# A change to a kernel

A Trainium2 kernel in raw Bass. Each change is traced through the code before it is run; then its result is given, and at the end why.

## The inputs

From the reference program:

~~~python
D_MODEL = 1024
BATCH = 1
SEQ = 256
DEPTH = 1
HEAD_DIM = 64
GRID_W = 64
NA_HEADS = 8
NA_WIN_ROWS = 8
NA_WIN_COLS = 16
NA_QCOL_BLOCK = 16
NA_KCOL_BLOCK = NA_QCOL_BLOCK + NA_WIN_COLS
DIL_CONFIGS = ((128, 1), (512, 4), (2048, 16))
DIL_HEADS_PER_GROUP = 4
DIL_N_GROUPS = len(DIL_CONFIGS)
DIL_QBLOCK = 64
ROT_DIM = HEAD_DIM // 4
ROPE_THETA = 500000.0
NA_WIDTH = NA_HEADS * HEAD_DIM
DIL_WIDTH = DIL_N_GROUPS * DIL_HEADS_PER_GROUP * HEAD_DIM
DIL_OUT_WIDTH = DIL_HEADS_PER_GROUP * HEAD_DIM
IN_WIDTH = 3 * NA_WIDTH + 3 * DIL_WIDTH + 2 * D_MODEL
PEER_HEADS = 8
PEER_NKEYS = 128
PEER_NEXPERTS = PEER_NKEYS * PEER_NKEYS
PEER_QDIM = 256
PEER_TOPK = 16
PEER_CHUNK = 256
PLE_DIM = 256
RMS_EPS = 1e-6
CHUNK = 64
Q_BLOCK = 128
MIX_WIDTH = D_MODEL
POOL_WIDTH = MIX_WIDTH // 2
POOL_WINDOWS = (2, 4, 8, 16)
POOL_GROUPS = len(POOL_WINDOWS)
POOL_GROUP_DIM = POOL_WIDTH // POOL_GROUPS
ATTN_WIDTH = MIX_WIDTH - POOL_WIDTH
DIFF_HEAD_DIM = 64
D_FF = 2816
EPS = 1e-6
def setup_inputs(seed=0):
    out = dict(first_inputs(seed))
    for name, value in second_inputs(seed + 1).items():
        if name != "x":
            out[name + "_2"] = value
    return out
def setup_inputs(seed=0):
    import zlib
    import numpy as np
    out = dict(_drawn_inputs(seed))
    spreads = {}
    factors = {'qk_norm_na': 3.072,
     'qk_norm_dil': 3.832,
     'norm_ple': 5.058,
     'lambda_q1_2': 2.919,
     'conv_b_2': 5.147,
     'pool_scale_2': 2.752,
     'attn_norm_g_2': 3.005,
     'norm_ffn_g_2': 3.534}
    for name, (base, spread) in spreads.items():
        noise = np.random.default_rng([zlib.crc32(name.encode()), seed]).standard_normal(out[name].shape)
        drawn = base * np.exp(spread * noise) if base else spread * noise
        out[name] = jnp.asarray(drawn.astype(out[name].dtype))
    for name, factor in factors.items():
        out[name] = (out[name] * factor).astype(out[name].dtype)
    return out
~~~

## The kernel

This version passes the check below. Parts that the changes do not touch are left out, as marked.

~~~python
import math
from contextlib import ExitStack
import numpy as np
import concourse.bass as bass
from concourse import mybir
T = 256
# ... lines 7 to 16 stand in the diff
for _n, _w in (("nmix", 8), ("nffn", 8), ("nple", 8), ("nmix2", 8), ("nffn2", 8), ("nfin", 8),
               ("qna", 1), ("kna", 1), ("qdil", 1), ("kdil", 1), ("psc", 4), ("ang", 4),
# ... lines 19 to 24 left out
for _n, _w in (("ident", 128), ("iota", 128), ("blk", 2), ("o1024", 1), ("o128", 1), ("one", 1),
# ... lines 26 to 42 left out
DENSE = (("w_in", 8, 46), ("wbna", 4, 8), ("wbdil", 2, 8), ("wout", 8, 8), ("wq", 8, 16),
         ("wple", 2, 8), ("wpg", 8, 8), ("w_in2", 8, 16), ("wo2", 8, 8), ("wup", 8, 44), ("wdn", 22, 8))
SLOT0 = {}
_at = 0
for _n, _k, _m in DENSE:
# ... lines 48 to 106 stand in the diff
        self.dry = True
    def sem(self, name):
# ... lines 109 to 111 left out
    def up(self, name, *keys, by=1):
        self.n[name] = self.n.get(name, 0) + by
        for k in keys:
            self.value[k] = (name, self.n[name])
        return self.sem(name), by
    def at(self, *key):
        if self.dry and key not in self.value:
            return None, 0
        name, n = self.value[key]
        return self.sem(name), n
# ... lines 122 to 124 left out
    def then_inc(self, *a):
        return self
# ... lines 127 to 134 left out
    def wait_ge(self, sem, v):
        if v > 0 and self.seen.get(id(sem), 0) < v:
            self.seen[id(sem)] = v
            self.e.wait_ge(sem, v)
def build(nc, A):
# ... lines 140 to 146 left out
    AX = mybir.AxisListType.X
# ... lines 148 to 150 left out
    with ctx:
        K = Count(lambda name: ctx.enter_context(nc.semaphore(name)))
        up, at, place = K.up, K.at, K.place
        class Arena:
            def __init__(self):
                self.ctx = ExitStack()
            def take(self, name, w, dt=f32):
                return self.ctx.enter_context(nc.sbuf_tensor(name, [128, w], dt))[:, :]
            def close(self):
                self.ctx.close()
        top_ = Arena()
# ... lines 162 to 173 stand in the diff
        HS = HSt.rearrange("p (s c t) -> p s c t", s=2, c=8)
        ao = Arena()
# ... lines 176 to 178 left out
        ar = Arena()
# ... lines 180 to 197 left out
        ar.close()
        ar = Arena()
        mrf = ar.take("mrf", 2048).rearrange("p (c t) -> p c t", c=8)
        mrg = ar.take("mrg", 4096, f32r).rearrange("p (s c t) -> p s c t", s=2, c=8)
        mrm = [ar.take(f"mrm{i}", 256) for i in range(3)]
# ... lines 203 to 215 stand in the diff
        Ssc = ar.take("Ssc", 4096).rearrange("p (a c n) -> p a c n", a=2, c=16)
        top = ar.take("top", 512).rearrange("p (a c n) -> p a c n", a=2, c=16)
        ixu = ar.take("ixu", 512).bitcast(u32).rearrange("p (a c n) -> p a c n", a=2, c=16)
        ixf = ar.take("ixf", 512).rearrange("p (a c n) -> p a c n", a=2, c=16)
        cand = qpc[:, 0:1792].rearrange("p (a h n) -> p a h n", a=2, h=8)
        scv = ar.take("scv", 256).rearrange("p (a h n) -> p a h n", a=2, h=8)
        posu = ar.take("posu", 256).bitcast(u32).rearrange("p (a h n) -> p a h n", a=2, h=8)
        abu = ar.take("abu", 1024).bitcast(u32).rearrange("p (b a h n) -> p b a h n", b=4, a=2, h=8)
        abf = ar.take("abf", 1024).rearrange("p (b a h n) -> p b a h n", b=4, a=2, h=8)
        far = ar.take("far", 256).rearrange("p (a h n) -> p a h n", a=2, h=8)
# ... lines 226 to 266 stand in the diff
        ar.close()
        ex.close()
        ar = Arena()
        actT = ar.take("actT", 44 * 256, f32r).rearrange("p (s c t) -> p s c t", s=2, c=22)
        ub = [ar.take(f"ub{i}", 512) for i in range(3)]
        ar.close()
        def bank(i, w=512):
            return PS[:, 512 * i:512 * i + w]
        def psum(*key):
            return bank(place.get(key, 0))
        def col(name, i=0, w=1):
            return CL[:, COLS[name][0] + i:COLS[name][0] + i + w]
        def con(name):
            return CC[:, C0[name][0]:C0[name][0] + C0[name][1]]
        def raw(n):
            return RAW[:, (n % NRAW) * 1024:(n % NRAW + 1) * 1024]
        def spl(n):
            at_ = (n % NSPL) * 2048
            return SPL[:, at_:at_ + 1024], SPL[:, at_ + 1024:at_ + 2048]
# ... lines 286 to 292 stand in the diff
        def run(gen):
            for _ in gen:
                pass
        def walk(cur, nch, kch, split, evac, half=False):
# ... lines 297 to 317 left out
        def sp_program(e):
# ... lines 319 to 324 left out
            def issue(n):
                kind, j = order[n]
# ... lines 327 to 333 stand in the diff
                    e.dma_start(bias, A["nab"]).then_inc(*up("nab", ("nab",), by=16))
                if n == SLOT0["wq"] + NSPL + NRAW:
# ... lines 336 to 351 stand in the diff
            e.dma_start(A["out"], HFt).then_inc(*up("out", ("out",), by=16))
            e.wait_ge(*at("out"))
        def pe_program(e):
            w = Once(e)
            used, turn, cur = {7: None}, {}, [0, 0]
            def take(ring, *key):
                banks = RINGS[ring]
                i = turn.get(ring, 0)
                turn[ring] = i + 1
                b = banks[i % len(banks)]
                if b in used:
                    w.wait_ge(*at("ev", *used[b]))
                used[b], place[key] = key, b
                return bank(b)
            def mm(out, l, r, start=True, stop=True, skip=False):
                return e.matmul(out, l, r, start=start, stop=stop, skip_group_check=skip)
# ... lines 368 to 472 left out
            pv = None
            def weighted(tag, i, n, values):
                nonlocal pv
                if i % 2 == 0:
                    pv = take("pv", tag, i // 2)
# ... lines 478 to 541 left out
            for n in range(17):
                next(gq, None)
                if n % 4 == 0 and n:
                    for a in range(2):
                        ps = take("scr", "sc", n // 4 - 1, a)
                        w.wait_ge(*at("keys"))
                        for j in range(4):
                            c = 4 * (n // 4 - 1) + j
                            w.wait_ge(*at("ev", "q", c))
                            t = mm(ps[:, j * 128:j * 128 + 128], qp[:, c, a * 128:a * 128 + 128], keysT[:, c % 2, :])
                        t.then_inc(*up("pe_key", ("full", "sc", n // 4 - 1, a)))
            acc_open = False
# ... lines 554 to 560 stand in the diff
                    t.then_inc(*up("pe_expert", ("used", cur[0]), ("full", "u", i)))
                    cur[0] += 1
                elif what == "turn":
                    for a in range(2):
                        ps = take("scr", "t3", a)
                        w.wait_ge(*at("selected"))
                        for b in range(3):
# ... lines 568 to 581 stand in the diff
                    if not acc_open:
# ... lines 583 to 588 stand in the diff
                    for c in range(8):
                        t = mm3(bank((0, 1, 4, 7)[c // 2])[:, (c % 2) * 256:(c % 2) * 256 + 256],
                                (hi[:, c, :], lo[:, c, :]), (s[:, 0:256], s[:, 256:512]),
                                i == 0 and c % 2 == 0, i == NE - 1 and c % 2 == 1, True)
                    t.then_inc(*up("pe_expert", ("used", cur[0]), ("v", i)))
                    cur[0] += 1
            for b in (0, 1, 4):
                used[b] = ("acc",)
# ... lines 597 to 601 left out
            for c in range(8):
                ps = take("scr", "rp", c)
                w.wait_ge(*at("ev", "qk2", c))
                mm(ps[:, 0:256], con("permr"), qk2[:, c, :]).then_inc(*up("pe_rotate", ("full", "rp", c)))
# ... lines 606 to 675 left out
        def act_program(e):
            w = Once(e)
            cur = [0, 0]
            def split(n):
                if n >= NSLOT:
                    return
                w.wait_ge(*at("raw", n))
                if n >= NSPL:
                    w.wait_ge(*at("used", n - NSPL))
                e.activation(spl(n)[0], raw(n), ACT.Copy).then_inc(*up("act_high", ("hi", n)))
# ... lines 686 to 691 left out
            def norm(j, split_=True):
# ... lines 693 to 698 left out
                if split_:
                    for c in range(8):
                        w.wait_ge(*at("hn", j, c))
                        if j:
                            w.wait_ge(*at("used", cur[0] - 1))
                        e.activation(HS[:, 0, c, :], HF[:, c, :], ACT.Copy).then_inc(*up("act_norm", ("hhi", j, c)))
            def copy_of(tag, dst, *key):
                w.wait_ge(*at("full", tag, *key[:1]))
                e.activation(dst, psum(tag, *key)[:, 0:256], ACT.Copy).then_inc(*up("act_copy", ("ev", tag, *key)))
            warm(ACT.Sqrt)
            for c in range(0, 8, 2):
                w.wait_ge(*at("x", c // 2))
                e.activation(HF[:, c, :], XT[:, c, :], ACT.Square).then_inc(*up("act_square", ("sq", 0, c)))
            split(0)
# ... lines 713 to 719 stand in the diff
                    w.wait_ge(*at("qksum", i - 3))
# ... lines 721 to 728 left out
            e.activation(lm[:, 2:4], psum("lam")[:, 0:2], ACT.Exp).then_inc(*up("act_copy", ("ev", "lam")))
            def softmax(tag, i, width, base):
# ... lines 731 to 735 left out
                t.then_inc(*up("act_exp", ("exp", tag, i)))
# ... lines 737 to 787 left out
            for n in range(17):
                next(gq, None)
                if n % 4 == 0 and n:
                    for a in range(2):
                        c4 = n // 4 - 1
                        w.wait_ge(*at("full", "sc", c4, a))
                        e.activation(Ssc[:, a, 4 * c4:4 * c4 + 4, :],
                                     psum("sc", c4, a).rearrange("p (c n) -> p c n", c=4),
                                     ACT.Copy).then_inc(*up("act_copy", ("ev", "sc", c4, a)))
            for what, i in peer_steps():
                if what == "u":
# ... lines 799 to 823 stand in the diff
                w.wait_ge(*at("apart", NE - 1))
                e.activation(pw[:, n, :], psum("ple", n)[:, 0:256], ACT.Copy).then_inc(*up("act_copy", ("ev", "ple", n)))
# ... lines 826 to 831 left out
            def pgate(n):
                w.wait_ge(*at("full", "pg", n))
                e.activation(pg[:, n, :], psum("pg", n)[:, 0:256], ACT.Sigmoid).then_inc(*up("act_copy", ("ev", "pg", n)))
# ... lines 835 to 894 left out
            def up_evac(n):
                f = n // 2
                uv = ub[f % 3].rearrange("p (j t) -> p j t", j=2)
                pv = psum("up", f).rearrange("p (j t) -> p j t", j=2)
# ... lines 899 to 914 left out
        def dve_program(e):
            w = Once(e)
            cur = [0, 0]
            def split(n):
                if n < NSLOT and low_on_dve(n):
                    hi, lo = spl(n)
                    w.wait_ge(*at("hi", n))
                    e.tensor_tensor(lo, raw(n), hi.bitcast(f32), ALU.subtract).then_inc(*up("dve_low", ("lo", n)))
            def low_of(hi, lo, x, *keys):
                return e.tensor_tensor(lo, x, hi.bitcast(f32), ALU.subtract).then_inc(*up("dve_part", *keys))
            def parts(hi, lo, x, *keys):
                e.tensor_copy(hi, x).then_inc(*up("dve_part", ("phi", *keys[0])))
                w.wait_ge(*at("phi", *keys[0]))
                return low_of(hi, lo, x, *keys)
# ... lines 929 to 942 left out
            def low(j, c):
                w.wait_ge(*at("hhi", j, c))
                e.tensor_tensor(HS[:, 1, c, :], HF[:, c, :], HS[:, 0, c, :].bitcast(f32),
                                ALU.subtract).then_inc(*up("dve_norm", ("hlo", j, c)))
            e.memset(SM[:, 62:63], 0.0).then_inc(*up("dve_set", ("zero",)))
            e.memset(SM[:, 63:64], RMS_EPS).then_inc(*up("dve_set", ("eps",)))
            for c in range(1, 8, 2):
                w.wait_ge(*at("x", c // 2))
                e.tensor_tensor(HF[:, c, :], XT[:, c, :], XT[:, c, :], ALU.mult).then_inc(*up("dve_norm", ("sq", 0, c)))
            split(0)
# ... lines 953 to 959 stand in the diff
                    e.tensor_copy(dst[:, n, :], psum(tag, n)[:, 0:256]).then_inc(*up("dve_qk", ("ev", tag, n)))
                return f
            def stats(tag, lo, hi, last, *keys):
                w.wait_ge(*at("qksum", last))
                e.tensor_scalar(ms[:, :, lo:hi], ssq[:, :, lo:hi], RMS_EPS, None, ALU.add).then_inc(
                    *up("dve_qk", ("ms", tag), *keys))
                w.wait_ge(*at("sd", tag))
                e.reciprocal(rsq[:, :, lo:hi], sd[:, :, lo:hi]).then_inc(*up("dve_qk", ("rsq", tag)))
# ... lines 968 to 970 left out
            def qk_scale(tag, dst, nq, n, gq, gk):
                w.wait_ge(*at("full", tag, "T"))
                e.tensor_copy(rsT[0:2 * n, :], psum(tag, "T")[0:2 * n, 0:256]).then_inc(*up("dve_qk", ("ev", tag, "T")))
# ... lines 974 to 1074 left out
            def residual(tag, j):
                def f(n):
                    w.wait_ge(*at("full", tag, n))
                    e.tensor_tensor(XT[:, n, :], XT[:, n, :], psum(tag, n)[:, 0:256],
                                    ALU.add).then_inc(*up("dve_x", ("xt", j, n), ("ev", tag, n)))
# ... lines 1080 to 1085 left out
            def top16(tag, probs):
                p = [(tag, i) for i in range(len(probs))]
                for k, (v, vt, it) in zip(p, probs):
                    e.max(vt[:, 0:8], v).then_inc(*up("dve_top", ("first", k)))
                for k, (v, vt, it) in zip(p, probs):
                    w.wait_ge(*at("first", k))
# ... lines 1092 to 1096 left out
                    w.wait_ge(*at("less", k))
                    e.max(vt[:, 8:16], v).then_inc(*up("dve_top", ("second", k)))
# ... lines 1099 to 1140 stand in the diff
                    e.tensor_tensor(cv, tv[:, :, 0, 0:4].unsqueeze(3).to_broadcast([128, 8, 4, 16]),
                                    tv[:, :, 1, :].unsqueeze(2).to_broadcast([128, 8, 4, 16]),
                                    ALU.add).then_inc(*up("dve_pick", ("cand0", a)))
                    cv = cand[:, a, :, 64:112].rearrange("p h (i j) -> p h i j", i=12)
# ... lines 1145 to 1250 stand in the diff
            for c in range(4):
                w.wait_ge(*at("v", NE - 1))
                e.tensor_tensor(XT[:, 2 * c:2 * c + 2, :], XT[:, 2 * c:2 * c + 2, :],
                                bank((0, 1, 4, 7)[c]).rearrange("p (j t) -> p j t", j=2), ALU.add).then_inc(
                    *up("dve_x", ("xt2", c), *[("ev", "acc"), ("bank7", 2)] * (c == 3)))
            def ple_square(n):
                w.wait_ge(*at("xt2", n // 2))
                e.tensor_tensor(HF[:, n, :], XT[:, n, :], XT[:, n, :], ALU.mult).then_inc(*up("dve_norm", ("sq", 2, n)))
# ... lines 1259 to 1269 left out
            e.tensor_scalar(ang, posf, con("invf"), None, ALU.mult).then_inc(*up("dve_angle", ("ang",)))
# ... lines 1271 to 1392 left out
            def up_evac(n):
                f = n // 2
                uv = ub[f % 3].rearrange("p (j t) -> p j t", j=2)
                pv = psum("up", f).rearrange("p (j t) -> p j t", j=2)
                w.wait_ge(*at("conv0", f))
                for j in range(2):
# ... lines 1399 to 1402 left out
                    e.scalar_tensor_tensor(uv[:, j, 2:256], pv[:, j, 0:254], col("cw0", c), uv[:, j, 2:256], ALU.mult,
                                           ALU.add).then_inc(*up("dve_conv", ("conv", f, j), *[("ev", "up", f)] * j))
                w.wait_ge(*at("silu", f))
                w.wait_ge(*at("conv", f, 1))
                e.tensor_tensor(uv[:, 0, :], uv[:, 0, :], uv[:, 1, :], ALU.mult).then_inc(*up("dve_conv", ("gated", f)))
# ... lines 1408 to 1412 left out
        def pool_program(e):
            w = Once(e)
            cur = [0, 0]
            def split(n):
                if n < NSLOT and not low_on_dve(n):
                    hi, lo = spl(n)
                    w.wait_ge(*at("hi", n))
                    e.tensor_tensor(lo, raw(n), hi.bitcast(f32), ALU.subtract).then_inc(*up("pool_low", ("lo", n)))
            def norm(j):
                for c in range(1, 8, 2):
# ... lines 1423 to 1429 stand in the diff
            w.wait_ge(*at("nab"))
            for h in range(8):
                for a in range(2):
                    e.tensor_tensor(bias4[:, h, a, :], bias4[:, h, a, :], c1v["mna"],
                                    ALU.add).then_inc(*up("pool_bias", ("biased",)))
# ... lines 1435 to 1444 left out
            for c in range(12):
                if c:
                    cosine(c - 1)
                if c % 2 == 1:
                    next(fill)
# ... lines 1450 to 1452 left out
            run(walk(cur, 8, 2, split, nothing))
# ... lines 1454 to 1473 stand in the diff
            norm(3)
# ... lines 1475 to 1536 left out
def _blocks(w, order=None, wide=()):
# ... lines 1538 to 1610 left out
    up = f("w_up_2")[0]
# ... lines 1612 to 1663 left out
~~~

## The check

Each version is built for the chip and then run in the instruction-level simulator with its race detector on. The run must end, and the outputs must be finite and agree with the reference within bounds. A version can fail by a data race, a semaphore race, a deadlock, NaN or inf, wrong values, a read of memory that it has not written, or a refusal by the build. The simulator fills memory that was never written with NaN and refuses most reads of bytes that still belong to an earlier tile.

## Change 1, to the kernel above

~~~diff
--- before.py
+++ after.py
@@ -7,10 +7,10 @@
 NEG = -1.0e30
 ROT_D = 16
 NE = 128
-STASH = 28
-QUART = 32
-NRAW = 5
-NSPL = 4
+NRAW = 4
+NSPL = 3
+ROUTED = 46
+BESIDE = 50
 RMS_EPS = 1e-6
 COLS = {}
 _at = 0
@@ -48,59 +48,54 @@
     SLOT0[_n] = _at
     _at += _k * _m // 8
 NDENSE = _at
-def expert_order():
-    order = [("U", u) for u in range(STASH)]
-    for v in range(NE):
-        order.append(("V", v))
-        if v + STASH < NE:
-            order.append(("U", v + STASH))
-    return order
 def load_order():
     order = [("D", i) for i in range(SLOT0["wple"])]
-    order += expert_order()
+    order += [("U", u) for u in range(NE)] + [("V", v) for v in range(NE)]
     order += [("D", i) for i in range(SLOT0["wple"], NDENSE)]
     return order
 NSLOT = len(load_order())
-SHARED = SLOT0["wple"] + STASH + 2 * (NE - STASH) + NSPL
-ROUTE = [0, 0, 0, 0, 4, 4, 4, 4, 2, 4, 4, 4, 4, 2, 2, 4, 4, 4, 4, 4, 5, 2, 6]
+EXPERT = SLOT0["wple"]
+AFTER = EXPERT + 2 * NE
 def low_on_dve(n):
-    return n % 2 == 1 and (n < 4 or n >= SHARED)
+    if EXPERT + ROUTED + 2 <= n < AFTER + NSPL:
+        return True
+    return n % 2 == 1 and (n < 4 or n >= AFTER)
 def peer_steps():
-    u, credit = 0, 0.0
-    for k, cost in enumerate(ROUTE):
-        yield "route", k
-        credit += cost
-        while credit >= 4 and u < STASH - 4:
-            credit -= 4
+    u = 0
+    while u < ROUTED:
+        yield "u", u
+        u += 1
+    yield "turn", 0
+    for m in range(T // 4):
+        yield "g", m
+        while (u - ROUTED) * (T // 4) < (m + 1) * BESIDE:
             yield "u", u
             u += 1
-    yield "turn", 0
-    beside = u
-    for n in range(32):
-        yield "g", n
-        while u < STASH and (STASH - u) * 32 >= (31 - n) * (STASH - beside):
-            yield "u", u
-            u += 1
-    ahead, credit, g, built = 0, 0.0, 32, 1
+    while u < NE:
+        yield "u", u
+        u += 1
+    ahead = 0
     for j in range(NE):
-        if j % QUART == 0 and j + QUART < NE:
-            credit, end = 0.0, 32 * (j // QUART + 2)
-        while ahead < min(j + 3, NE) and ahead // QUART < built:
+        while ahead < min(j + 4, NE):
             yield "a", ahead
             ahead += 1
-            if ahead == NE:
-                yield "late", 0
+        if j == NE // 2:
+            yield "late", 0
         yield "v", j
-        credit += 32 / 28
-        while credit >= 1:
-            credit -= 1
-            if g < min(end, 128):
-                yield "g", g
-                g += 1
-                built = g // 32
-        if j + STASH < NE:
-            yield "u", u
-            u += 1
+def gates_before(u):
+    n = 0
+    for what, i in peer_steps():
+        if what == "g":
+            n += 1
+        elif what == "u" and i == u:
+            return n
+def slots_before(m):
+    n = 0
+    for what, i in peer_steps():
+        if what == "u":
+            n += 1
+        elif what == "g" and i == m:
+            return n
 class Count:
     def __init__(self, make):
         self.make, self.sems, self.n, self.value, self.place = make, {}, {}, {}, {}
@@ -162,12 +157,18 @@
         RAW = top_.take("RAW", NRAW * 1024)
         SPL = top_.take("SPL", NSPL * 2048, f32r)
         XTt = top_.take("XT", 2048)
-        HFt = top_.take("HF", 2048)
         HSt = top_.take("HS", 4096, f32r)
         CC = top_.take("CC", NC0)
         CL = top_.take("CL", NCOL)
         SM = top_.take("SM", 64)
         RS = top_.take("RS", 256)
+        ar = Arena()
+        HFt = ar.take("HF", 2048)
+        ar.close()
+        ar = Arena()
+        oh = [ar.take(f"oh{i}", 1024).rearrange("p (b j n) -> p b j n", b=2, j=4) for i in range(2)]
+        ar.close()
+        asp = [top_.take(f"asp{i}", 512, f32r) for i in range(4)]
         PS = ctx.enter_context(nc.psum_tensor("PS", [128, 4096], f32))
         XT = XTt.rearrange("p (c t) -> p c t", c=8)
         HF = HFt.rearrange("p (c t) -> p c t", c=8)
@@ -203,13 +204,12 @@
         ar.close()
         ao.close()
         ex = Arena()
-        GS = ex.take("GS", STASH * 256)
-        T3 = ex.take("T3", 5 * 256, bf16)
-        IOB = ex.take("IOB", 1024, bf16)
-        PLr = ex.take("PLr", 1024, f32r)
-        T3v = T3.rearrange("p (b t) -> p b t", b=5)
-        iota8 = IOB.rearrange("p (i j) -> p i j", j=8)
+        T3f = ex.take("T3f", 768).rearrange("p (b t) -> p b t", b=3)
         ar = Arena()
+        GB = ar.take("GB", NE * 256).rearrange("p (i t) -> p i t", t=256)
+        ar.close()
+        ar = Arena()
+        ar.take("first", 58 * 256)
         keysT = ar.take("keysT", 256).rearrange("p (a n) -> p a n", a=2)
         qpc = ar.take("qpc", 4096)
         qp = qpc.rearrange("p (c t) -> p c t", c=16)
@@ -226,41 +226,35 @@
         eqs = [ar.take(f"eqs{i}", 2048).rearrange("p (h k j) -> p h k j", h=8, k=16) for i in range(2)]
         sel = ar.take("sel", 768).rearrange("p (b a n) -> p b a n", b=3, a=2)
         ssum = ar.take("ssum", 32).rearrange("p (b a h) -> p b a h", b=2, a=2)
-        eq0 = eqs[0].rearrange("p h k j -> p (h k j)")
-        T3f = eq0[:, 0:768].rearrange("p (b t) -> p b t", b=3)
-        rest = eq0[:, 768:1280].rearrange("p (b t) -> p b t", b=2)
         ar.close()
         ar = Arena()
-        G = ar.take("G", 64 * 256).rearrange("p (i t) -> p i t", t=256)
-        oh = [ar.take(f"oh{i}", 1024 + 24 * QUART, bf16) for i in range(3)]
-        asp = [ar.take(f"asp{i}", 512, f32r) for i in range(4)]
-        ar.close()
-        pF = GS[:, 0:512]
+        pF = ar.take("pF", 512)
+        PLr = ar.take("PLr", 1024, f32r)
         pS = PLr.rearrange("p (s c t) -> p s c t", s=2, c=2)
-        pw = GS[:, 2048:4096].rearrange("p (c t) -> p c t", c=8)
-        ar = Arena()
         c2 = ar.take("c2", NC2)
         posi = ar.take("posi", 256).bitcast(i32)
-        pg = ar.take("pg", 2048).rearrange("p (c t) -> p c t", c=8)
+        poolw = ar.take("poolw", 512).rearrange("p (g n) -> p g n", g=4)
         posf = ar.take("posf", 256)
         ang = ar.take("ang", 256)
         kq = ar.take("kq", 256)
         cosr = ar.take("cosr", 256)
         sinr = ar.take("sinr", 256)
+        LATE = 20
+        pw = ar.take("pw", 2048).rearrange("p (c t) -> p c t", c=8)
+        pg = ar.take("pg", 2048).rearrange("p (c t) -> p c t", c=8)
         pT_ = ar.take("pT", 1024).rearrange("p (c t) -> p c t", c=4)
         qk2 = ar.take("qk2", 2048).rearrange("p (c t) -> p c t", c=8)
         v2 = ar.take("v2", 1024).rearrange("p (a n) -> p a n", a=2)
         mxf = [ar.take(f"mxf{i}", 256) for i in range(3)]
         mixT = ar.take("mixT", 4096, f32r).rearrange("p (s c t) -> p s c t", s=2, c=8)
-        poolw = ar.take("poolw", 512).rearrange("p (g n) -> p g n", g=4)
         wab = [ar.take(f"wab{i}", 256) for i in range(2)]
         wcd = [ar.take(f"wcd{i}", 256) for i in range(2)]
         dT = ar.take("dT", 1024).rearrange("p (c t) -> p c t", c=4)
         rm = [ar.take(f"rm{i}", 256) for i in range(2)]
         sb2 = [ar.take(f"sb2_{i}", 768) for i in range(4)]
         sb3 = [ar.take(f"sb3_{i}", 384) for i in range(2)]
-        osb = GS[:, 4096:5120].rearrange("p (c t) -> p c t", c=4)
-        osq = [GS[:, 5120 + 256 * i:5376 + 256 * i] for i in range(3)]
+        osb = ar.take("osb", 1024).rearrange("p (c t) -> p c t", c=4)
+        osq = [ar.take(f"osq{i}", 256) for i in range(3)]
         sst = ar.take("sst", 48).rearrange("p (h n) -> p h n", h=4)
         rs2 = ar.take("rs2", 24).rearrange("p (b a n) -> p b a n", b=3, a=2)
         mdf = c2[:, 0:384]
@@ -286,7 +280,8 @@
         ident = con("ident")
         ssq = bank(7)[:, 64:144].rearrange("p (a n) -> p a n", a=2)
         ssq2 = bank(7)[:, 64:72].rearrange("p (a n) -> p a n", a=2)
-        RINGS = {"lin": (0, 1), "scr": (2, 3), "pv": (4,), "tr": (5, 6), "fb": (2, 3, 0, 1)}
+        RINGS = {"lin": (0, 1), "scr": (2, 3), "pv": (4,), "tr": (5, 6), "fb": (2, 3, 0, 1),
+                 "u": (5, 6, 4), "g": (2, 3, 0, 1)}
         order = load_order()
         src = {"D": A["dense"], "U": A["eu"], "V": A["ev"]}
         GAINS = ("nmix", "nffn", "nple", "nmix2", "nffn2", "nfin")
@@ -327,7 +322,6 @@
                 if n >= NRAW:
                     w.wait_ge(*at("lo", n - NRAW))
                 e.dma_start(raw(n), src[kind][j]).then_inc(*up(f"raw{n % NRAW}", ("raw", n), by=16))
-            first = SLOT0["wple"] + 2 * NE
             for n in range(NSLOT):
                 if n == NRAW:
                     e.dma_start(c1, A["c1"]).then_inc(*up("c1", ("c1",), by=16))
@@ -336,16 +330,11 @@
                     w.wait_ge(*at("xt", 1, 7))
                     w.wait_ge(*at("used", SLOT0["wq"] - 1))
                     e.dma_start(keysT.rearrange("p a n -> p (a n)"), A["keysT"]).then_inc(*up("keys", ("keys",), by=16))
-                if n == first - 3 + NSPL + NRAW:
-                    w.wait_ge(*at("apart", NE - 1))
+                if n == EXPERT + NE + LATE + NSPL + NRAW:
+                    w.wait_ge(*at("apart", LATE - 1))
                     e.dma_start(pF, A["pT"]).then_inc(*up("p", ("p",), by=16))
-                if n == first + 2 + NSPL + NRAW:
-                    w.wait_ge(*at("used", first - 1))
-                    w.wait_ge(*at("apart", NE - 1))
-                    w.wait_ge(*at("gev", 127))
                     e.dma_start(c2, A["c2"]).then_inc(*up("c2", ("c2",), by=16))
                     e.dma_start(posi, A["pos"].partition_broadcast(128)).then_inc(*up("pos", ("pos",), by=16))
-                if n == first + 10 + NSPL + NRAW:
                     e.dma_start(poolw.rearrange("p g n -> p (g n)"), A["poolw"]).then_inc(*up("poolw", ("poolw",), by=16))
                 issue(n)
             w.wait_ge(*at("hn", 5, 7))
@@ -554,7 +543,7 @@
             for what, i in peer_steps():
                 if what == "u":
                     hi, lo = slot()
-                    ps = take("tr", "u", i)
+                    ps = take("u", "u", i)
                     for c in range(8):
                         w.wait_ge(*at("hlo", 1, c))
                         t = mm3(ps[:, 0:256], (hi[:, c, :], lo[:, c, :]), rhs_h(c), c == 0, c == 7)
@@ -568,14 +557,12 @@
                             t = e.transpose(ps[:, b * 128:b * 128 + 128], sel[:, b, a, :], ident)
                         t.then_inc(*up("pe_turn", ("full", "t3", a)))
                 elif what == "g":
-                    o = oh[i % 3]
-                    w1 = o[:, 0:1024].rearrange("p (i j) -> p i j", j=8)
-                    w2 = o[:, 1024:1024 + 24 * QUART].rearrange("p (k i j) -> p k i j", k=3, j=8)
-                    ps = take("scr", "g", i)
+                    if i >= 4:
+                        w.wait_ge(*at("stored", i - 4))
+                    ps = take("g", "g", i)
                     w.wait_ge(*at("marks", i))
-                    for j in range(8):
-                        for k in range(3):
-                            t = mm(ps[:, j * QUART:j * QUART + QUART], w1[:, :, j], w2[:, k, :, j], k == 0, k == 2)
+                    for j in range(4):
+                        t = mm(ps[:, j * 128:j * 128 + 128], oh[i % 2][:, 0, j, :], oh[i % 2][:, 1, j, :])
                     t.then_inc(*up("pe_gate", ("full", "g", i)))
                 elif what == "v":
                     hi, lo = slot()
@@ -583,6 +570,7 @@
                         acc_open = True
                         for b in (0, 1, 4):
                             w.wait_ge(*at("ev", *used[b]))
+                        w.wait_ge(*at("stored", T // 4 - 1))
                         w.wait_ge(*at("std", 1))
                     w.wait_ge(*at("apart", i))
                     s = asp[i % 4]
@@ -713,7 +701,6 @@
             split(1)
             norm(0)
             split(2)
-            split(3)
             def qk_square(i, tag, n, dst):
                 w.wait_ge(*at("ev", tag, n))
                 if i >= 3:
@@ -799,25 +786,25 @@
                     split(cur[0] + NSPL)
                     cur[0] += 1
                     w.wait_ge(*at("full", "u", i))
-                    if i >= STASH:
-                        w.wait_ge(*at("apart", i - STASH))
-                    e.activation(GS[:, (i % STASH) * 256:(i % STASH) * 256 + 256], psum("u", i)[:, 0:256],
-                                 ACT.Gelu).then_inc(*up("act_gelu", ("ev", "u", i)))
+                    ps, t = psum("u", i)[:, 0:256], 4 * gates_before(i)
+                    if t < T:
+                        e.activation(GB[:, i, t:T], ps[:, t:T],
+                                     ACT.Gelu).then_inc(*up("act_gelu", ("gelu", i), *[("ev", "u", i)] * (t == 0)))
+                    if t:
+                        e.activation(ps[:, 0:t], ps[:, 0:t], ACT.Gelu).then_inc(*up("act_gelu", ("gelu", i)))
+                    if i == ROUTED - 12:
+                        w.wait_ge(*at("shifted"))
+                        e.activation(sel[:, 2], sel[:, 2], ACT.Exp).then_inc(*up("act_exp", ("expg",)))
                 elif what == "v":
                     split(cur[0] + NSPL)
                     cur[0] += 1
-                elif what == "route" and i in (13, 21):
-                    a = int(i == 21)
-                    w.wait_ge(*at("shifted", a))
-                    e.activation(sel[:, 2, a, :], sel[:, 2, a, :], ACT.Exp).then_inc(*up("act_exp", ("expg", a)))
                 elif what == "g":
-                    q, n = divmod(i, 32)
+                    n = slots_before(i)
                     w.wait_ge(*at("full", "g", i))
-                    if q >= 2:
-                        w.wait_ge(*at("apart", 32 * (q - 1) - 1))
-                    gq_ = G[:, QUART * (q % 2):QUART * (q % 2) + QUART, 8 * n:8 * n + 8]
-                    e.activation(gq_, psum("g", i)[:, 0:8 * QUART].rearrange("p (j i) -> p i j", j=8),
-                                 ACT.Copy).then_inc(*up("act_gates", ("ev", "g", i), ("gev", i)))
+                    w.wait_ge(*at("ev", "t3", 1))
+                    e.activation(GB[:, n:NE, 4 * i:4 * i + 4],
+                                 psum("g", i).rearrange("p (t i) -> p i t", t=4)[:, n:NE, :],
+                                 ACT.Copy).then_inc(*up("act_gates", ("stored", i)))
             warm(ACT.Sqrt)
             def ple(n):
                 w.wait_ge(*at("full", "ple", n))
@@ -953,7 +940,6 @@
             split(1)
             norm(0)
             split(2)
-            split(3)
             def qk_copy(tag, dst):
                 def f(n):
                     w.wait_ge(*at("full", tag, n))
@@ -1099,42 +1085,32 @@
                 for k, (v, vt, it) in zip(p, probs):
                     w.wait_ge(*at("second", k))
                     e.max_index(it[:, 8:16], vt[:, 8:16], v).then_inc(*up("dve_top", ("where2", k), ("top", tag)))
-            def look_up(a, on_dve):
+            def look_up(a):
                 for b in range(2):
                     ab = abf[:, b, a].unsqueeze(3).to_broadcast([128, 8, 16, 16])
                     io = con("iota")[:, 0:16].unsqueeze(1).unsqueeze(1).to_broadcast([128, 8, 16, 16])
+                    w.wait_ge(*at("ab"))
                     if a:
                         w.wait_ge(*at("pick", 0, b))
-                    w.wait_ge(*at("ab", a))
                     e.tensor_tensor(eqs[b], ab, io, ALU.is_equal).then_inc(*up("dve_pick", ("eq", a, b)))
-                    if b in on_dve:
-                        w.wait_ge(*at("eq", a, b))
-                        iv = ixf[:, a].rearrange("p (h b) n -> p h b n", b=2)[:, :, b, :]
-                        e.tensor_tensor(eqs[b], eqs[b], iv.unsqueeze(2).to_broadcast([128, 8, 16, 16]),
-                                        ALU.mult).then_inc(*up("dve_pick", ("picked", a, b)))
-            def found(a):
-                for b in (1, 0):
+                for b in range(2):
+                    iv = ixf[:, a].rearrange("p (h b) n -> p h b n", b=2)[:, :, b, :]
+                    w.wait_ge(*at("eq", a, b))
+                    e.tensor_tensor(eqs[b], eqs[b], iv.unsqueeze(2).to_broadcast([128, 8, 16, 16]),
+                                    ALU.mult).then_inc(*up("dve_pick", ("picked", a, b)))
+                for b in range(2):
                     w.wait_ge(*at("picked", a, b))
                     e.tensor_reduce(sel[:, b, a, :].rearrange("p (h k) -> p h k", h=8), eqs[b], AX,
                                     ALU.add).then_inc(*up("dve_pick", ("pick", a, b)))
-                g_ = sel[:, 2, a, :].rearrange("p (h k) -> p h k", h=8)
-                w.wait_ge(*at("expg", a))
-                e.tensor_reduce(ssum[:, 0, a], g_, AX, ALU.add).then_inc(*up("dve_pick", ("gsum", a)))
-                w.wait_ge(*at("gsum", a))
-                e.reciprocal(ssum[:, 1, a], ssum[:, 0, a]).then_inc(*up("dve_pick", ("grec", a)))
-                w.wait_ge(*at("grec", a))
-                e.tensor_tensor(g_, g_, ssum[:, 1, a].unsqueeze(2).to_broadcast([128, 8, 16]),
-                                ALU.mult).then_inc(*up("dve_pick", ("selected",)[:a] or ("selected0",)))
             def route():
                 for c in range(0, 16, 4):
                     for a in range(2):
                         w.wait_ge(*at("ev", "sc", c // 4, a))
                         top16(("s", c, a), [(Ssc[:, a, c + i, :], top[:, a, c + i, :], ixu[:, a, c + i, :])
                                             for i in range(4)])
-                        yield
                 w.wait_ge(*at("top", ("s", 12, 1)))
+                e.tensor_copy(ixf, ixu).then_inc(*up("dve_pick", ("ixf",)))
                 for a in range(2):
-                    e.tensor_copy(ixf[:, a], ixu[:, a]).then_inc(*up("dve_pick", ("ixf", a)))
                     tv = top[:, a].rearrange("p (h b) n -> p h b n", b=2)
                     cv = cand[:, a, :, 0:64].rearrange("p h (i j) -> p h i j", i=4)
                     w.wait_ge(*at("full", "sc", 3, 1))
@@ -1145,106 +1121,91 @@
                     e.tensor_tensor(cv, tv[:, :, 0, 4:16].unsqueeze(3).to_broadcast([128, 8, 12, 4]),
                                     tv[:, :, 1, 0:4].unsqueeze(2).to_broadcast([128, 8, 12, 4]),
                                     ALU.add).then_inc(*up("dve_pick", ("cand", a)))
-                    yield
-                    if a:
-                        look_up(0, [])
-                        yield
+                for a in range(2):
                     w.wait_ge(*at("cand", a))
-                    for h in range(0, 8, 2):
+                    for h in range(0, 8, 4):
                         top16(("c", h, a), [(cand[:, a, h + i, :], scv[:, a, h + i, :], posu[:, a, h + i, :])
-                                            for i in range(2)])
-                        yield
-                    w.wait_ge(*at("top", ("c", 6, a)))
-                    if a:
-                        found(0)
-                        yield
-                    for i, (n_, op_) in enumerate(((4, ALU.logical_shift_right), (15, ALU.bitwise_and),
-                                                   (2, ALU.logical_shift_right), (3, ALU.bitwise_and))):
-                        e.tensor_scalar(abu[:, i, a], posu[:, a], n_, None, op_).then_inc(*up("dve_pick", ("bits", a)))
-                    g_ = sel[:, 2, a, :].rearrange("p (h k) -> p h k", h=8)
-                    e.tensor_tensor(g_, scv[:, a], scv[:, a, :, 0:1].to_broadcast([128, 8, 16]),
-                                    ALU.subtract).then_inc(*up("dve_pick", ("shifted", a)))
-                    w.wait_ge(*at("bits", a))
-                    e.tensor_copy(abf[:, :, a], abu[:, :, a]).then_inc(*up("dve_pick", ("abf", a)))
-                    w.wait_ge(*at("abf", a))
-                    e.tensor_scalar(far[:, a], abf[:, 0, a], 4.0, None, ALU.is_ge).then_inc(*up("dve_pick", ("far", a)))
-                    w.wait_ge(*at("far", a))
-                    e.tensor_tensor(abf[:, 2:4, a], abf[:, 2:4, a], abf[:, 0:2, a],
-                                    ALU.subtract).then_inc(*up("dve_pick", ("ab1", a)))
-                    w.wait_ge(*at("ab1", a))
-                    e.tensor_tensor(abf[:, 2:4, a], abf[:, 2:4, a], far[:, a].unsqueeze(1).to_broadcast([128, 2, 8, 16]),
-                                    ALU.mult).then_inc(*up("dve_pick", ("ab2", a)))
-                    w.wait_ge(*at("ab2", a))
-                    e.tensor_tensor(abf[:, 0:2, a], abf[:, 0:2, a], abf[:, 2:4, a],
-                                    ALU.add).then_inc(*up("dve_pick", ("ab3", a)))
-                    w.wait_ge(*at("ab3", a))
-                    e.scalar_tensor_tensor(abf[:, 0, a], far[:, a], -12.0, abf[:, 0, a], ALU.mult,
-                                           ALU.add).then_inc(*up("dve_pick", ("ab", a)))
-                    yield
-                look_up(1, [1])
-                yield
-                found(1)
+                                            for i in range(4)])
+                w.wait_ge(*at("top", ("c", 4, 1)))
+                g_ = sel[:, 2].rearrange("p a (h k) -> p a h k", h=8)
+                for a in range(2):
+                    e.tensor_tensor(g_[:, a], scv[:, a], scv[:, a, :, 0:1].to_broadcast([128, 8, 16]),
+                                    ALU.subtract).then_inc(*up("dve_pick", ("shifted",)))
+                for i, (n_, op_) in enumerate(((4, ALU.logical_shift_right), (15, ALU.bitwise_and),
+                                               (2, ALU.logical_shift_right), (3, ALU.bitwise_and))):
+                    e.tensor_scalar(abu[:, i], posu, n_, None, op_).then_inc(*up("dve_pick", ("bits",)))
+                w.wait_ge(*at("bits"))
+                e.tensor_copy(abf, abu).then_inc(*up("dve_pick", ("abf",)))
+                w.wait_ge(*at("abf"))
+                e.tensor_scalar(far, abf[:, 0], 4.0, None, ALU.is_ge).then_inc(*up("dve_pick", ("far",)))
+                e.tensor_tensor(abf[:, 2:4], abf[:, 2:4], abf[:, 0:2], ALU.subtract).then_inc(*up("dve_pick", ("ab1",)))
+                w.wait_ge(*at("ab1"))
+                for b in range(2):
+                    e.tensor_tensor(abf[:, 2 + b], abf[:, 2 + b], far, ALU.mult).then_inc(*up("dve_pick", ("ab2",)))
+                w.wait_ge(*at("ab2"))
+                e.tensor_tensor(abf[:, 0:2], abf[:, 0:2], abf[:, 2:4], ALU.add).then_inc(*up("dve_pick", ("ab3",)))
+                w.wait_ge(*at("ab3"))
+                e.scalar_tensor_tensor(abf[:, 0], far, -12.0, abf[:, 0], ALU.mult,
+                                       ALU.add).then_inc(*up("dve_pick", ("ab",)))
+                w.wait_ge(*at("ixf"))
+                look_up(0)
+                look_up(1)
+                w.wait_ge(*at("expg"))
+                for a in range(2):
+                    e.tensor_reduce(ssum[:, 0, a], g_[:, a], AX, ALU.add).then_inc(*up("dve_pick", ("gsum",)))
+                w.wait_ge(*at("gsum"))
+                e.reciprocal(ssum[:, 1], ssum[:, 0]).then_inc(*up("dve_pick", ("grec",)))
+                w.wait_ge(*at("grec"))
+                for a in range(2):
+                    e.tensor_tensor(g_[:, a], g_[:, a], ssum[:, 1, a].unsqueeze(2).to_broadcast([128, 8, 16]),
+                                    ALU.mult).then_inc(*up("dve_pick", ("selected",)))
             def marks(m):
-                q, n = divmod(m, 32)
-                o = oh[m % 3]
-                ats = [T3v[:, b, 8 * n:8 * n + 8] for b in range(5)]
-                w1 = o[:, 0:1024].rearrange("p (i j) -> p i j", j=8)
-                w2 = o[:, 1024:1024 + 24 * QUART].rearrange("p (k i j) -> p k i j", k=3, j=8)
-                w.wait_ge(*at("gates3"))
-                if m >= 3:
-                    w.wait_ge(*at("full", "g", m - 3))
-                e.tensor_tensor(w2[:, 2], iota8[:, QUART * q:QUART * q + QUART, :],
-                                ats[1].unsqueeze(1).to_broadcast([128, QUART, 8]),
-                                ALU.is_equal).then_inc(*up("dve_mark", ("mark2", m)))
-                e.tensor_tensor(w1, iota8, ats[0].unsqueeze(1).to_broadcast([128, 128, 8]),
-                                ALU.is_equal).then_inc(*up("dve_mark", ("mark1", m)))
-                w.wait_ge(*at("mark2", m))
-                for k in range(3):
-                    e.tensor_tensor(w2[:, k], w2[:, 2], ats[2 + k].unsqueeze(1).to_broadcast([128, QUART, 8]),
-                                    ALU.mult).then_inc(*up("dve_mark", *[("marks", m)] * (k == 2)))
-            routing = route()
+                if m >= 2:
+                    w.wait_ge(*at("full", "g", m - 2))
+                for j in range(4):
+                    t = 4 * m + j
+                    e.tensor_scalar(oh[m % 2][:, 0, j, :], con("iota"), T3f[:, 0, t:t + 1], None, ALU.is_equal)
+                    q = e.tensor_scalar(oh[m % 2][:, 1, j, :], con("iota"), T3f[:, 1, t:t + 1], T3f[:, 2, t:t + 1],
+                                        ALU.is_equal, ALU.mult)
+                q.then_inc(*up("dve_mark", ("marks", m)))
+            route()
             for what, i in peer_steps():
-                if what == "route":
-                    next(routing)
-                elif what == "turn":
-                    run(routing)
+                if what == "turn":
                     for a in range(2):
                         w.wait_ge(*at("full", "t3", a))
                         e.tensor_copy(T3f[:, :, a * 128:a * 128 + 128],
                                       psum("t3", a)[:, 0:384].rearrange("p (b t) -> p b t", b=3)).then_inc(
                             *up("dve_turn", ("ev", "t3", a)))
                     w.wait_ge(*at("ev", "t3", 1))
-                    e.tensor_copy(T3v[:, 0:3, :], T3f).then_inc(*up("dve_turn", ("gate1",)))
-                    w.wait_ge(*at("gate1"))
-                    e.tensor_tensor(rest[:, 0, :], T3f[:, 2, :], T3v[:, 2, :],
-                                    ALU.subtract).then_inc(*up("dve_turn", ("rest1",)))
-                    w.wait_ge(*at("rest1"))
-                    e.tensor_copy(T3v[:, 3, :], rest[:, 0, :]).then_inc(*up("dve_turn", ("gate2",)))
-                    w.wait_ge(*at("gate2"))
-                    e.tensor_tensor(rest[:, 1, :], rest[:, 0, :], T3v[:, 3, :],
-                                    ALU.subtract).then_inc(*up("dve_turn", ("rest2",)))
-                    w.wait_ge(*at("rest2"))
-                    e.tensor_copy(T3v[:, 4, :], rest[:, 1, :]).then_inc(*up("dve_turn", ("gate3",)))
-                    e.tensor_copy(iota8, con("iota").unsqueeze(2).to_broadcast([128, 128, 8])).then_inc(
-                        *up("dve_turn", ("gates3",)))
-                elif what in "uv":
+                    marks(0)
+                    marks(1)
+                elif what == "u":
+                    split(cur[0] + NSPL)
+                    cur[0] += 1
+                    t = 4 * gates_before(i)
+                    if t:
+                        w.wait_ge(*at("gelu", i))
+                        w.wait_ge(*at("stored", t // 4 - 1))
+                        e.tensor_tensor(GB[:, i, 0:t], GB[:, i, 0:t], psum("u", i)[:, 0:t],
+                                        ALU.mult).then_inc(*up("dve_gated", ("ev", "u", i)))
+                elif what == "v":
                     split(cur[0] + NSPL)
                     cur[0] += 1
                 elif what == "g":
-                    if i % 32 == 0:
-                        marks(i)
-                        marks(i + 1)
-                    if i % 32 < 30:
+                    n = slots_before(i)
+                    if i < T // 4 - 2:
                         marks(i + 2)
+                    w.wait_ge(*at("gelu", n - 1))
+                    w.wait_ge(*at("full", "g", i))
+                    e.tensor_tensor(GB[:, 0:n, 4 * i:4 * i + 4], GB[:, 0:n, 4 * i:4 * i + 4],
+                                    psum("g", i).rearrange("p (t i) -> p i t", t=4)[:, 0:n, :],
+                                    ALU.mult).then_inc(*up("dve_gated", ("gated4", i), ("ev", "g", i)))
                 elif what == "a":
-                    g = GS[:, (i % STASH) * 256:(i % STASH) * 256 + 256]
+                    w.wait_ge(*at("gated4", T // 4 - 1))
                     w.wait_ge(*at("ev", "u", i))
-                    w.wait_ge(*at("gev", 32 * (i // QUART) + 31))
-                    e.tensor_tensor(g, g, G[:, i % 64, :], ALU.mult).then_inc(*up("dve_gated", ("gatedu", i)))
-                    w.wait_ge(*at("gatedu", i))
                     if i >= 4:
                         w.wait_ge(*at("v", i - 4))
-                    parts(asp[i % 4][:, 0:256], asp[i % 4][:, 256:512], g, ("apart", i))
+                    parts(asp[i % 4][:, 0:256], asp[i % 4][:, 256:512], GB[:, i, :], ("apart", i))
                 elif what == "late":
                     w.wait_ge(*at("p"))
                     parts(PLr[:, 0:512], PLr[:, 512:1024], pF, ("psplit",))
@@ -1423,7 +1384,7 @@
                     w.wait_ge(*at("hhi", j, c))
                     e.tensor_tensor(HS[:, 1, c, :], HF[:, c, :], HS[:, 0, c, :].bitcast(f32),
                                     ALU.subtract).then_inc(*up("pool_norm", ("hlo", j, c)))
-            for n in range(4):
+            for n in range(NSPL):
                 split(n)
             run(walk(cur, 8, 8, split, nothing))
             w.wait_ge(*at("c1"))
@@ -1454,20 +1415,10 @@
             run(walk(cur, 8, 8, split, nothing))
             norm(1)
             run(walk(cur, 16, 8, split, nothing))
-            def look_up(a, bs):
-                for b in bs:
-                    w.wait_ge(*at("eq", a, b))
-                    iv = ixf[:, a].rearrange("p (h b) n -> p h b n", b=2)[:, :, b, :]
-                    e.tensor_tensor(eqs[b], eqs[b], iv.unsqueeze(2).to_broadcast([128, 8, 16, 16]),
-                                    ALU.mult).then_inc(*up("pool_pick", ("picked", a, b)))
             for what, i in peer_steps():
                 if what in "uv":
                     split(cur[0] + NSPL)
                     cur[0] += 1
-                elif what == "route" and i == 15:
-                    look_up(0, (0, 1))
-                elif what == "route" and i == 22:
-                    look_up(1, (0,))
             run(walk(cur, 8, 2, split, nothing))
             norm(2)
             run(walk(cur, 8, 8, split, nothing))
~~~

### Trace

1. Hunks in order.
- Constants: NRAW 5→4, NSPL 4→3, ROUTED=46, BESIDE=50; STASH and QUART go.
- Load order: all U slots, then all V. `low_on_dve` and `peer_steps` are rewritten; `gates_before` and `slots_before` are new.
- SBUF: HF, `oh` and `asp` share one place after RS. GS/G become `GB` (128 rows of 256 fp32), with routing buffers behind `first` (58 rows); the late arena gains pF, PLr, pw, osb, osq.
- PSUM rings: `u` (5,6,4), `g` (2,3,0,1).
- SP: pF, c2, posi, poolw after `apart` 19.
- PE: gates as four fp32 matmuls per step; new waits on `stored`.
- ACT: Gelu into GB or in place in PSUM; gate stores; one `expg`.
- DVE: routing runs in one piece, new `marks`, gating multiplies. Pool loses its look-up work.
- `split(3)` is dropped; Pool's first splits go to NSPL.

2. Do three split slots still line up? ACT starts splits 0, 1, 2, and each step calls `split(cur[0] + NSPL)`, waiting `used` n-3. With EXPERT=E, step u 0 makes slot E+3 and u 45 makes E+48. Pool makes lows to E+47, DVE from E+48 to AFTER+2. Both call the complementary test, so each low has one writer. PE at u i needs a low issued at step i-3, so this has no cycle.

3. DVE runs `route()` before any of its u steps. It waits `expg`, which ACT issues at u 34 after `shifted`. PE's u 0..34 need Pool's lows only, since DVE's first expert slot is E+48. At u 45 DVE splits E+48, whose `hi` needs `used` E+45, a slot whose low is Pool's. No deadlock there.

4. Space in bytes. Top part before, without CC and CL: 20480+32768+8192+8192+16384+256+1024 = 87296; expert part 28672+2560+2048+4096+65536+10752+8192 = 121856; sum 209152. After: 16384+24576+8192+16384+256+1024+8192 = 75008, and 3072+131072 = 134144; sum 209152. The sum is the same. Routing ends at 14848+17696 = 32544 floats, inside GB's 32768. NC2 is left out, but the rest of the late arena is about 25 thousand floats.

5. HF, `oh` and `asp` are each 2048 floats at one place. Can `marks(0)` overwrite HF still being read? It follows `full` t3, PE's u steps waited every `hlo` 1, and `hlo` follows `hhi`. `asp` over `oh`: "a" waits `at("gated4", T // 4 - 1)`, issued after `full` g 63, so PE has finished reading. HF is next written after `v` 127 through `xt2`. All three handovers are ordered.

6. GB rows 58 and up lie on the routing buffers. Before the turn only u 0..45 are written. The first write above is ACT's store at g 0, after `w.wait_ge(*at("ev", "t3", 1))`. That follows PE's reading of `sel` and the `selected` count, which is later than all picks. The first u past 45 comes after g 0. Ordered.

7. The gate split, by hand. For g 0, n=46: DVE multiplies rows 0..45, columns 0..3, and ACT stores rows 46..127. Then u 46 has t=4: ACT puts Gelu of columns 4..255 in GB and of 0..3 in PSUM; DVE multiplies the stored gates by that. In the middle, `slots_before(m)` counts exactly the rows whose `gates_before` is at most m, so every row and column gets one Gelu and one gate. For g 63, n=96, a nonempty range; u 96..127 have t=256, so only the in-place branch runs, after `stored` 63. No element is missed.

8. Do ACT and DVE race in GB? ACT stores rows n and up, DVE works on rows below n; DVE at u i waits both `gelu` i and `stored` t/4-1. Later stores begin above row i. The reads at "a" wait `gated4` 63 and `ev` u i. Disjoint or ordered.

9. PSUM u banks: for t=0 ACT gives `ev`; otherwise DVE does, after `gelu` i. Key `gelu` is raised twice for 0<t<256, and the later count stands. PE's reuse waits `ev`. Bank 4 last holds u 125, whose `ev` is awaited by `for b in (0, 1, 4)`.

10. PSUM g banks: ACT and DVE both wait `full` g i and both read `psum("g", i)`, and nothing orders these two reads. ACT can issue its copy right after Gelu n-1, the signal DVE awaits, so they can overlap on one bank and all quadrants. No bytes are written, so this is no read-write race; but the Trainium skill (PSUM — Partial Sum Buffer) says on silicon that reads of one bank by two engines collide. Whether the simulator flags two reads is not shown. PE's rewrite waits `stored` i-4 and `ev` g i-4, so writes against both readers are ordered. This stays open as a risk.

11. `marks`: eight `tensor_scalar` calls with only the last incremented. The Trainium skill (TensorE page) calls VectorE's queue strict FIFO, and PE waits for the last. Reuse of `oh[m % 2]` waits `full` g m-2. T3f scalars are both fp32; two pointer scalars must have the same dtype. Four fp32 matmuls of one-hot by gate fill 512 columns, one bank; the `(t i)` view matches.

12. V phase: "a" runs to j+3 and needs `v` j-1, an earlier step. At E+128+27 SP waits `apart` 19, reached before v 16; SP's preceding load of V 26 needs the low of V 22, later than that, so no cycle. pF, PLr, posi and poolw with c2 are 2304+NC2 floats against 5120 freed; NC2 is unseen, though LATE appears sized for it. `late` at j=64 follows `apart` 67. `pw` waits `apart` 127.

13. Routing arithmetic: `ab1` to `ab` wait at each read after write; `look_up(1)` waits `pick` 0 before rewriting eqs; `ixf` is awaited. cand over qpc waits `full` sc 3 1. The flat 5-D operands `abf[:, 2:4]` are contiguous and can be merged. PSUM operands: one per DVE instruction.

14. Weighing: dataflow, slots, space and values close. What remains open is the unordered pair of reads of a g bank in step 10, a bank conflict if the check counts reads; then NC2. The riskiest new access with a closing line is the g 0 store over the routing buffers, closed by ACT's wait on `ev` t3 1. The forecast is a pass, with B the likeliest failure.

Verdict before the run: it passes the check (chance of passing: 69 in 100).

### Result

The version failed with a data race.

~~~text
PsumBankConflict: PSUM bank conflict (core 0): Activation READ(PS) and the earlier DVE READ(PS) both use PSUM bank 2, partitions 0-31, and nothing orders them: the earlier instruction is DVE instruction #543 and engine Activation is only synchronized with DVE instructions through #526.
Prior Instruction I-15589 : DVE TensorTensor wait:S[s_act_gelu]>=46 out=[dt.float32@GB_set:[[32768, 128], [256, 46], [1, 4]]] in=[dt.float32@GB_set:[[32768, 128], [256, 46], [1, 4]], dt.float32@PS_set+1024:[[4096, 128], [1, 46], [128, 4]]] op=AluOpType.mult  update:S[s_dve_gated]++1
Current Instruction I-13039 : ACT Activation wait:S[s_dve_turn]>=2 out=[dt.float32@GB_set+11776:[[32768, 128], [256, 82], [1, 4]]] in=[dt.float32@PS_set+1070:[[4096, 128], [1, 82], [128, 4]], 0, 1, 0] func=ActivationFunctionType.Copy  update:S[s_act_gates]++1
~~~

## Trying a fix

Step 10 found it. At g 0, DVE's multiply (rows 0 to 45, instruction #543) and the Activation copy (rows 46 to 127) both read bank 2; Activation is synchronized only through #526. DVE must wait for `stored` i, which also makes `ev` g i follow both readers.

~~~diff
--- before.py
+++ after.py
@@ -1197,4 +1197,5 @@
                         marks(i + 2)
                     w.wait_ge(*at("gelu", n - 1))
+                    w.wait_ge(*at("stored", i))
                     w.wait_ge(*at("full", "g", i))
                     e.tensor_tensor(GB[:, 0:n, 4 * i:4 * i + 4], GB[:, 0:n, 4 * i:4 * i + 4],
~~~

Every DVE read of a g bank now follows Activation's read of it. Activation's store at g i needs `full` g i, whose `marks` DVE issued two gate steps earlier, and u work from earlier steps, so the wait adds no cycle. The u banks already pass from Activation to DVE by `gelu` i. No count or space changes. The run stopped at g 0, so a later fault, in the unseen late space NC2 or the final values, may still show. Chance of passing: 72 in 100.

The patched version passed the check.

The pass confirms that this wait orders the pair in all 64 gate steps without a deadlock; it was not run on a chip. It cures the fault and gives up the overlap of the two reads within a step. The forecast's "two gate steps earlier" is false for g 0 and g 1: `marks(0)` and `marks(1)` are issued at the turn. Activation waiting for `gated4` i is another place for the order.

## Why change 1 failed

The Trainium skill's page "PSUM — Partial Sum Buffer" gives the deciding rule: two engines may not access one bank and quadrant at once, reads against reads included. Before the change only Activation read a gate bank; DVE multiplied from the SBUF copy `G`, after `gev`. On a chip, the page measured a ScalarE read overlapping a VectorE read to raise `PSUM_COLLISION`, mostly with wrong data.

The trace in hindsight. Step 10 found the pair and cited the rule, then left it open because "Whether the simulator flags two reads is not shown." Step 14 still forecast a pass. The rule and the printed waits were enough to show a breach on the chip; only the message shows that the check counts two reads.

Step 12 recounts correctly: V 26 is slot E+154, one before the pF load at E+155, and its load waits for the low of slot E+150, which is V 22. Step 5's ordering through `hhi` and `hlo` holds, and so does step 4's sum of 209152 bytes. NC2, the other open risk, is not what failed: the patched version leaves that layout alone and passed.

With DVE waiting for `stored` i, `ev` g i follows both reads, so PE's own waits on `stored` have become redundant.

To carry over. When a change lets two engines access the same PSUM bank and quadrant, look for a wait that orders the two accesses, even if their columns differ and both only read; a shared wait on the producing matmul does not order two readers.
